# A change to a kernel

A Trainium2 kernel in raw Bass. Each change is traced through the code before it is run; then its result is given, and at the end why.

## The inputs

From the reference program:

~~~python
D_MODEL = 1024
BATCH = 1
SEQ = 1024
DEPTH = 1
DEC_BATCH = 8
DEC_SEQ = 4
PAST_LEN = 512
PAGE_SIZE = 128
N_META = 16
MIX_WIDTH = D_MODEL
POOL_WIDTH = MIX_WIDTH // 2
POOL_WINDOWS = (2, 4, 8, 16)
POOL_GROUP = POOL_WIDTH // len(POOL_WINDOWS)
POOL_HIST = max(POOL_WINDOWS) - 1
ATTN_WIDTH = MIX_WIDTH - POOL_WIDTH
HEAD_DIM = 64
N_HEADS = ATTN_WIDTH // HEAD_DIM
SB_BLOCK = 128
SB_BIAS_HI = -2.0
SB_BIAS_LO = -9.0
N_GROUPS = 4
EXPERTS_PER_GROUP = 8
N_EXPERTS = N_GROUPS * EXPERTS_PER_GROUP
TOP_K = 2
D_EXPERT = D_MODEL // 2
MOE_BLOCK = 64
EPS = 1e-6
kernel_name = 'hymba_pool_stickbreak_hmoe_step'
_drawn_inputs = setup_inputs
def setup_inputs(seed: int = 0) -> dict:
    key = jax.random.key(seed)
    ks = jax.random.split(key, 24)
    f32 = jnp.float32
    n_pages = PAST_LEN // PAGE_SIZE
    n_used = DEC_BATCH * n_pages
    n_phys = n_used + n_used // 4
    nrm = lambda k, shape, s: jax.random.normal(k, shape, f32) * s
    page_table = jax.random.permutation(ks[5], n_phys)[:n_used].reshape(DEC_BATCH, n_pages).astype(jnp.int32)
    sb_bias = jnp.broadcast_to(jnp.linspace(SB_BIAS_HI, SB_BIAS_LO, N_HEADS, dtype=f32), (DEPTH, N_HEADS)) + nrm(ks[20], (DEPTH, N_HEADS), 0.05)
    return {
        'x_prompt': nrm(ks[0], (BATCH, SEQ, D_MODEL), 1.0),
        'x_sample': nrm(ks[1], (DEC_BATCH, DEC_SEQ, D_MODEL), 1.0),
        'cache_k': nrm(ks[2], (DEPTH, n_phys, PAGE_SIZE, N_HEADS, HEAD_DIM), 1.0),
        'cache_v': nrm(ks[3], (DEPTH, n_phys, PAGE_SIZE, N_HEADS, HEAD_DIM), 1.0),
        'state_pool': nrm(ks[4], (DEPTH, DEC_BATCH, POOL_HIST, POOL_WIDTH), 1.0),
        'page_table': page_table,
        'meta_tokens': nrm(ks[6], (N_META, D_MODEL), 1.0),
        'norm_mix': 1.0 + nrm(ks[7], (DEPTH, D_MODEL), 0.02),
        'w_in': nrm(ks[8], (DEPTH, D_MODEL, POOL_WIDTH + 3 * ATTN_WIDTH), D_MODEL ** -0.5),
        'g_q': 1.0 + nrm(ks[9], (DEPTH, HEAD_DIM), 0.02),
        'g_k': 1.0 + nrm(ks[10], (DEPTH, HEAD_DIM), 0.02),
        'sb_bias': sb_bias,
        'w_pool': nrm(ks[11], (DEPTH, len(POOL_WINDOWS), POOL_GROUP, POOL_GROUP), POOL_GROUP ** -0.5),
        'pool_scale': 1.0 + nrm(ks[12], (DEPTH, POOL_WIDTH), 0.02),
        'w_out': nrm(ks[13], (DEPTH, MIX_WIDTH, D_MODEL), MIX_WIDTH ** -0.5),
        'norm_ffn': 1.0 + nrm(ks[14], (DEPTH, D_MODEL), 0.02),
        'w_group': nrm(ks[15], (DEPTH, D_MODEL, N_GROUPS), D_MODEL ** -0.5),
        'w_expert': nrm(ks[16], (DEPTH, D_MODEL, N_EXPERTS), D_MODEL ** -0.5),
        'w_gate': nrm(ks[17], (DEPTH, N_EXPERTS, D_MODEL, D_EXPERT), D_MODEL ** -0.5),
        'w_up': nrm(ks[18], (DEPTH, N_EXPERTS, D_MODEL, D_EXPERT), D_MODEL ** -0.5),
        'w_down': nrm(ks[19], (DEPTH, N_EXPERTS, D_EXPERT, D_MODEL), D_EXPERT ** -0.5),
    }
def setup_inputs(seed=0):
    import zlib
    import numpy as np
    out = dict(_drawn_inputs(seed))
    spreads = {}
    factors = {'g_q': 23.775, 'pool_scale': 2.938, 'norm_ffn': 3.341}
    for name, (base, spread) in spreads.items():
        noise = np.random.default_rng([zlib.crc32(name.encode()), seed]).standard_normal(out[name].shape)
        drawn = base * np.exp(spread * noise) if base else spread * noise
        out[name] = __import__('jax').numpy.asarray(drawn.astype(out[name].dtype))
    for name, factor in factors.items():
        out[name] = (out[name] * factor).astype(out[name].dtype)
    return out
~~~

## The kernel

This version passes the check below. Parts that the changes do not touch are left out, as marked.

~~~python
import math
import concourse.bass as bass
from concourse import mybir
F32 = mybir.dt.float32
F32R = mybir.dt.float32r
I32 = mybir.dt.int32
U32 = mybir.dt.uint32
ACT = mybir.ActivationFunctionType
ALU = mybir.AluOpType
AXX = mybir.AxisListType.X
P = 128
D = 1024
KT = D // P
SEQ, META = 1024, 16
TP = SEQ + META
DB, DS = 8, 4
# ... lines 17 to 19 left out
ROWS = [min(P, T - P * t) for t in range(NT)]
LAST = NT - 1
TAILP = TP - P * LAST
H, HD = 8, 64
HP = H // 2
PW = 512
AW = H * HD
# ... lines 27 to 29 left out
PAST, PAGE = 512, 128
NPG = PAST // PAGE
EPS = 1e-6
CG = 256
NK = TP
SQ = 4
# ... lines 36 to 58 left out
        self.eng, self.sem, self.n = eng, sem, 0
# ... lines 60 to 68 left out
def hybrid_step(nc, x_prompt, x_sample, cache_k, cache_v, state_pool, page_table, meta_tokens,
                norm_mix, w_in, g_q, g_k, sb_bias, w_pool, pool_scale, w_out, norm_ffn,
                w_group, w_expert, w_gate, w_up, w_down,
                y_all, k_all, v_all, pool_p, pool_s):
    base = 16512
    end = 229344
    def place(name, shape, dtype, at):
        size = 4
        for n in shape[1:]:
            size *= n
        size = -(-size // 32) * 32
        assert base <= at and at + size <= end, (name, at, size, end)
        return nc.alloc_sbuf_tensor_at(name, shape, dtype, offset=at), at + size
# ... lines 82 to 86 left out
    for i in range(2):
        for lst, nm, dt in ((w_raw, "w_raw", F32), (w_hi, "w_hi", F32R), (w_lo, "w_lo", F32R)):
            tns, at = place(f"{nm}{i}", [P, KT, CG], dt, at)
# ... lines 90 to 100 left out
    vv, at_m = place("vv", [P, NT, AW], F32, at)
    xt = []
    at = at_m
# ... lines 104 to 109 left out
    for i in range(2):
        tns, at = place(f"sq{i}", [P, CG], F32, at)
        sq.append(tns)
    for i in range(NKN):
        tns, at = place(f"kn{i}", [P, CG], F32, at)
# ... lines 115 to 133 left out
    smp_mask, at = place("smp_mask", [P, DB // SQ, ROWS[-1]], F32, at)
# ... lines 135 to 140 left out
    pt_sb, at = place("pt_sb", [1, DB * NPG], I32, at)
    at_u = at
    u_ext, at = place("u_ext", [P, NG, 16 + TP], F32, at_m)
# ... lines 144 to 150 left out
    wsum, at = [], at_u
# ... lines 152 to 154 left out
    NVS = 4
    v_up = [place(f"v_up{i}", [P, AW], F32, at_u + 4 * AW * i)[0] for i in range(NVS)]
    unseen, at = place("unseen", [P, NK], F32, at_w)
    qz, at = place("qz", [P, HP, DB, 32], F32, at)
    dv_tail, at = place("dv_tail", [TAILP, AW], F32, at)
    o_sb, at = place("o_sb", [P, AW], F32, at)
    NARROW = 4 * P
# ... lines 162 to 166 left out
    for i in range(2):
        at_sum.append(at)
        tns, at = place(f"qsum{i}", [P, 2, NT, P], F32, at)
        qT_sum.append(tns)
    assert at <= at_q, (at, at_q)
    smp_keep, at = place("smp_keep", [P, NKS + 1], F32, at_keep[0] + 8 * NARROW)
    assert at <= at_keep[1]
    smp_w, at = place("smp_w", [P, NKS], F32, at_keep[1] + 8 * NARROW)
    assert at <= at_sum[0]
    smp_wT, at = place("smp_wT", [P, NPG + 1, P], F32, at_sum[0] + 4 * NARROW)
    assert at <= at_sum[1]
    slot = 4 * PAGE * SQ * NPG
    at_k = [at_u, at_m + 512]
    pgk = [place(f"pgk{i}", [PAGE, SQ, NPG, P], F32, at_k[i])[0] for i in range(2)]
# ... lines 181 to 196 stand in the diff
            tns, at = place(f"{nm}{n}", [P, KT, OCOLS[n][1]], F32R, at)
            lst.append(tns)
    assert at <= at_q
    assert at_m + 512 + 2 * w_part <= at_c and at_e + 2 * w_part <= at_m + 512
    size = 4 * KT * F
    at_cat, at_wo, at_xm = [[at + size * j for j in range(n)] for at, n in ((at_x, 4), (at_w, 3), (at_q, 3))]
    at_ring = [at_cat[0], at_cat[1], at_xm[0], at_cat[2], at_xm[1]] + at_wo + [at_cat[3], at_xm[2]]
    NWS = len(at_ring)
    w_ring = [place(f"w_ring{n}", [P, KT, F], F32, at)[0] for n, at in enumerate(at_ring)]
    assert 3 * size == 6 * 8 * KT * P
    assert at_w + 3 * size <= at_q and at_q + 3 * size <= at_e + size
    xg, xeT, yo = [], [], []
    at = at_e + size
    for i in range(2):
# ... lines 211 to 223 left out
    hT, at = place("hT", [P, FT, CAP], F32, at_u)
    sgl, at = place("sgl", [CAP, F], F32, at)
    hid, at = place("hid", [CAP, F], F32, at)
    gffn, at = place("gffn", [P, D], F32, at_u)
    nT = [place(f"nT{i}", [P, KT, P], F32, at_e + 4 * D * i)[0] for i in range(2)]
    junk2, at = place("junk2", [P, D], F32, at_e + 8 * D)
    assert at <= at_e + size
# ... lines 231 to 240 left out
    (before, ones, io_row, io4, io8, jt, tok, prow, gmx, goh, gex, gw, oh, mx, gt, rk, tr, rsum, eb, bsum) = table(at_a, at_ss, (
        ("before", [P, P], F32), ("ones", [P, P], F32), ("io_row", [P, P], F32), ("io4", [P, NGRP], F32),
        ("io8", [P, EPG], F32), ("jt", [P, OVMAX], F32), ("tok", [P, NT], F32), ("prow", [P, 1], F32), ("gmx", [P, NT], F32),
        ("goh", [P, NT, NGRP], F32), ("gex", [P, NT, NGRP], F32), ("gw", [P, NT], F32), ("oh", [P, 2, NT, EPG], F32),
        ("mx", [P, 2, NT], F32), ("gt", [P, 2, NT], F32), ("rk", [P, 2, NT], F32), ("tr", [P, 2, NT], F32),
        ("rsum", [P, NT], F32), ("eb", [P, NT, NE], F32), ("bsum", [P, NT, NE], F32)))
# ... lines 247 to 257 left out
    bank = nc.alloc_psum_tensor("bank", [P, 8, 512], F32)
# ... lines 259 to 262 left out
    def proj_ps(s):
        return bank[:, 2 + s % 4, 0:CG]
    def head_ps(s):
        return bank[:, 6 + s % 2, 0:2 * P].rearrange("p (c n) -> p c n", n=P)
    Z_PAST, Z_NEW, O_SMP = 1, 3, 3
# ... lines 268 to 273 left out
    o_smp_ps = bank[:, O_SMP, :]
# ... lines 275 to 280 left out
    TAIL = units.index((LAST, 0))
    def o_ps(t):
        return bank[:, 6 + tiles.index(t) % 2, :].rearrange("p (c n) -> p c n", n=P)
    def width(u):
        return P * (units[u][0] + 1) if u != TAIL else TP
    def last_unit(t):
        return max(u for u in range(NU) if units[u][0] == t)
    def scored(u):
        return u + 1 if u < TAIL else u + 4
# ... lines 290 to 295 left out
    def groups(u):
        full = width(u) // P
        found = []
        for c in range(0, full, 4):
            n = min(4, full - c)
            found += [[(0, c, n), (1, c, n)]] if n <= 2 else [[(0, c, n)], [(1, c, n)]]
        if u == TAIL:
            found.append([(0, LAST, 1), (1, LAST, 1)])
        return found
    NSG = DB // SQ
    NKEY = NSG * HP
    NARROW_FROM = min(u for u in range(NU) if width(u) <= NARROW and u > TAIL)
    def key_turn(k):
# ... lines 309 to 314 stand in the diff
        n = i - pool_from
        return n if 0 <= n < len(pool_slots) else None
    def pool_count(n):
        return sum(len(pieces) for pieces in pool_slots[:n + 1])
    ring = []
    for i in range(NU + 2):
        for k in range(NKEY):
# ... lines 322 to 330 stand in the diff
    ring_at = {what: n for n, (what, _) in enumerate(ring)}
    def freed_by(n):
        eng = ring[n][1]
        return eng, len([1 for _, e in ring[:n + 1] if e == eng])
    def turned(*what):
        return ring_at[what] + 1
    def copied(*what):
        return freed_by(ring_at[what])[1]
    def smp_out(part, g, rows):
        lo = TAILP + SQ * DS * g
        return cat_tail[rows, part, HP:KT, lo:lo + SQ * DS].rearrange("p c (b j) -> p b c j", j=DS)
    SMP_STEP = P - 2 * DS
    def smp_in(n, half, rows):
        v = bank[rows, 4 + n % 2, 0:HP * SMP_STEP].rearrange("p (c n) -> p c n", n=SMP_STEP)
        wide = bank[rows, 4 + n % 2, :].rearrange("p (c b e) -> p b c e", c=HP, e=32)
        return wide[:, 0:SQ, :, DS * half:DS * half + DS]
    def sem(name):
        return nc.alloc_semaphore(name)
# ... lines 349 to 386 left out
    s_vup = [sem(f"v_shifted_loaded{i}") for i in range(NVS)]
# ... lines 388 to 394 left out
    s_zp = sem("sample_past_scores")
    s_sg = sem("keep_ready")
    s_sgn = sem("sample_new_keep")
    s_sgp = sem("sample_past_keep")
    s_p = sem("products_ready")
    s_am = sem("sample_weights_ready")
    s_t = sem("banks_transposed")
    s_te = sem("banks_copied_by_act")
    s_td = sem("banks_copied_by_dve")
    s_ava = sem("even_head_summed")
    s_avb = sem("odd_head_summed")
    s_avs = sem("sample_values_summed")
    s_os = sem("sample_o_copied")
    s_oh = sem("o_hi_ready")
# ... lines 409 to 415 stand in the diff
    s_wol = sem("w_out_lo_ready")
    s_xr = [sem(f"residual_loaded{t}") for t in range(NT)]
    s_wo = sem("w_out_product")
    s_xm = sem("residual_added")
    s_wr = sem("router_weights_loaded")
    s_tbl = sem("router_tables_ready")
    s_zr = sem("zero_rows_ready")
    s_ssq2 = sem("sumsq2_ready")
    s_ms2 = sem("meansq2_ready")
    s_rms2 = sem("rms2_ready")
    s_n2 = sem("ffn_normed")
    s_n2T = sem("ffn_transposed")
    s_n2c = sem("ffn_copied")
# ... lines 429 to 462 left out
    first_col = {"u": 0, "q": PW, "k": PW + AW, "v": PW + 2 * AW}
# ... lines 464 to 484 left out
    def tile_done(t):
        return wsteps.index((NO - 1, t)) + 1
# ... lines 487 to 503 left out
    k_scr = nc.dram_tensor("k_scr", [DB, NPG, PAGE, AW], F32).ap()
    v_scr = nc.dram_tensor("v_scr", [DB, NPG, PAGE, AW], F32).ap()
# ... lines 506 to 543 left out
    def loaded(b, i, j):
# ... lines 545 to 567 left out
    with nc.allow_non_contiguous_dma(reason="small vectors and broadcasts"), blk as block:
        @block.sync
        def _(sp):
# ... lines 571 to 583 left out
            def load_w(n, k=slice(0, KT)):
                kind, half = order[n]
                c = first_col[kind] + half * CG
                if n >= 2:
                    sp.wait_ge(s_whi, n)
                    sp.wait_ge(s_wlo, n)
                loaded = s_hld if k.stop < KT else s_wld[n % 2]
                sp.dma_start(w_raw[n % 2][:, k, :], w_in_v[:, k, c:c + CG]).then_inc(loaded, 16)
            def copy_page(n):
                src, dst = ((cache_k, k_scr), (cache_v, v_scr))[n // (DB * NPG)]
                b, j = n // NPG % DB, n % NPG
                page = sp.value_load(pt_sb[0:1, b * NPG + j:b * NPG + j + 1], min_val=0, max_val=cache_k.shape[0] - 1)
                sp.dma_start(dst[b, j].rearrange("(a p) d -> a p d", a=1),
                             src[bass.ds(page, 1), :, :, :].rearrange("a p h d -> a p (h d)")).then_inc(s_cp, 16)
            def load_v_up(t):
                if t >= NVS:
# ... lines 600 to 606 stand in the diff
                    sp.dma_start(dst[0:TAILP, :], v_all[P * t - 1:TP - 1, :]).then_inc(loaded, 16)
            load_x(0)
            sp.dma_start(gmix[:, :], norm_mix.to_broadcast([P, D])).then_inc(s_const, 16)
            load_w(0, slice(0, KT // 2))
            load_x(1)
            load_w(0, slice(KT // 2, KT))
            load_x(2)
            load_w(1)
            load_x(3)
            sp.dma_start(gq_bc[:, :], g_q.to_broadcast([P, HD])).then_inc(s_gain, 16)
            sp.dma_start(gk_bc[:, :], g_k.to_broadcast([P, HD])).then_inc(s_gain, 16)
            sp.dma_start(pt_sb[:, :], page_table.rearrange("(a b) j -> a (b j)", a=1)).then_inc(s_pt, 16)
            sp.wait_ge(s_pt, 16)
            for s in range(NS):
# ... lines 621 to 630 left out
                if kind == "v":
                    sp.wait_ge(s_v, s + 1)
                    sp.dma_start(v_all[row0(t):row0(t) + r, half * CG:half * CG + CG],
                                 vv[0:r, t, half * CG:half * CG + CG]).then_inc(s_vst, 16)
                elif kind == "k":
                    m = s - NV
                    sp.wait_ge(s_kn, m + 1)
                    sp.dma_start(k_all[row0(t):row0(t) + r, half * CG:half * CG + CG],
                                 kn[m % NKN][0:r, :]).then_inc(s_kst[m % NKN], 16)
                if s == NV:
# ... lines 641 to 645 left out
                    for out, src in consts:
                        sp.dma_start(out, src).then_inc(s_cst2, 16)
# ... lines 648 to 652 left out
                    copy_page(s - PAGE_FROM)
            for n in range(NS - PAGE_FROM, 2 * DB * NPG):
                copy_page(n)
            sp.wait_ge(s_ur, 2)
            sp.dma_start(pool_p, up_rows[TAILP - HIST:TAILP, :]).then_inc(s_ust, 16)
            sp.dma_start(u_scr, us_rows[:, :]).then_inc(s_uscr, 16)
            sp.dma_start(pool_s[:, 0:HIST - DS, :], state_pool[:, DS:HIST, :]).then_inc(s_ust, 16)
            sp.wait_ge(s_cp, 16 * 2 * DB * NPG)
            def load_keys(k):
                g, hp = k // HP, k % HP
                if k >= 2:
                    sp.wait_ge(s_t, turned("keys", k - 2, SQ - 1))
                for b in range(SQ):
                    src = k_scr[SQ * g + b].rearrange("j p f -> p j f")[:, :, P * hp:P * hp + P]
# ... lines 667 to 676 stand in the diff
            sp.wait_ge(s_d, NG)
            load_keys(0)
# ... lines 679 to 700 stand in the diff
            for t in tiles:
                lo = P * t - META
                if t == 0:
                    sp.dma_start(xmid[0:META, 0, :], meta_tokens).then_inc(s_xr[t], 16)
                    sp.dma_start(xmid[META:P, 0, :], x_prompt[0, 0:P - META, :]).then_inc(s_xr[t], 16)
                elif t < LAST:
                    sp.dma_start(xmid[:, t, :], x_prompt[0, lo:lo + P, :]).then_inc(s_xr[t], 32)
                else:
                    sp.dma_start(xmid[0:TAILP, t, :], x_prompt[0, lo:SEQ, :]).then_inc(s_xr[t], 16)
# ... lines 710 to 716 stand in the diff
            sp.dma_start(w_r[:, :, 0:NGRP], w_group.rearrange("(p kt) e -> p kt e", p=P)).then_inc(s_wr, 16)
            sp.dma_start(w_r[:, :, NGRP:NGRP + NE], w_expert.rearrange("(p kt) e -> p kt e", p=P)).then_inc(s_wr, 16)
            def load_half(j, e, b, i, half):
                part = (gate_v, up_v, down_v)[j][slice(e, e + 1) if type(e) is int else bass.ds(e, 1)].rearrange("a p k f -> (a p) k f")
                dst = weights_of(b, i, j)
                h = dst.shape[1] // 2
                k = slice(h * half, h * half + h)
                sp.dma_start(dst[:, k, :], part[:, k, :]).then_inc(s_wl[slot_of(b, i, j)][half], 16)
            def load_part(q):
                b, j = parts[q]
                for half in range(2):
                    free_part(q, half)
                    load_half(j, b, b, b % 2, half)
            def free_part(q, half):
# ... lines 731 to 793 left out
        def _(pool):
            chain = Chain(pool, s_pool)
            chain.link(pool.memset(one_col[:, :], 1.0))
            chain.link(pool.memset(ident[:, :], 1.0))
            pool.affine_select(out=ident[:, :], in_=ident[:, :], compare_op=ALU.is_equal, fill=0.0, base=0,
                               pattern=[[-1, P]], channel_multiplier=1).then_inc(s_ident, 1)
            chain.link(pool.memset(tail_mask[:, :], 0.0))
            for j in range(4):
                part = tail_mask[32 * j:32 * j + 32, :]
                chain.link(pool.affine_select(out=part, in_=part, compare_op=ALU.is_gt, fill=1.0, base=0,
                                              pattern=[[-1, TAILP]], channel_multiplier=1))
            chain.link(pool.memset(v_up[0][0:1, :], 0.0))
            chain.link(pool.iota(pint[:, 0:1], [[0, 1]], base=0, channel_multiplier=1))
            chain.link(pool.iota(col48[:, :], [[1, ROWS[-1]]], base=0, channel_multiplier=0,
                                 allow_small_or_imprecise_dtypes=True))
            pool.iota(rcnt[:, :], [[1, 16]], base=1, channel_multiplier=0,
                      allow_small_or_imprecise_dtypes=True).then_inc(s_mask, 1)
            def v_step(t):
                pool.wait_ge(s_vup[t % NVS], 16 * (t // NVS + 1))
                rows = slice(0, P if t < LAST else TAILP)
                out = vv[:, t, :] if t < LAST else dv_tail[:, :]
                pool.tensor_tensor(out, vv[rows, t, :], v_up[t % NVS][rows, :], ALU.subtract).then_inc(s_dv, 1)
            for t in range(LAST):
                v_step(t)
            pool.wait_ge(s_kn, NQK)
            pool.wait_ge(s_kt, NQK)
            pool.wait_ge(s_xT, NT)
            for i in range(NKN):
                pool.wait_ge(s_kst[i], 16 * len([m for m in range(2 * NT) if m % NKN == i]))
            chain.link(pool.memset(u_ext[:, :, 0:16], 0.0))
            pool.memset(es[:, :, :, 0:1], 0.0).then_inc(s_pad, 1)
            pool.wait_ge(s_pr, ends[6])
            pool.wait_ge(s_wlo, 8)
            chain.link(pool.memset(unseen[:, :], 0.0))
            pool.affine_select(out=unseen[:, NK - P:NK], in_=unseen[:, NK - P:NK], compare_op=ALU.is_gt, fill=1.0,
# ... lines 829 to 833 left out
            def diff(g):
# ... lines 835 to 837 left out
                src, n = u_ext[:, g, :], 1
                srcs = es[:, g, :, :]
                k = 0
                while n < w:
                    dst, dsts = wsum[k % 2], wsmall[k % 2]
                    chain.done(pool.tensor_tensor(dst[:, 2 * n - 1:16 + TP], src[:, 2 * n - 1:16 + TP],
                                                  src[:, n - 1:16 + TP - n], ALU.add))
# ... lines 845 to 847 left out
                    src, srcs, n, k = dst, dsts, 2 * n, k + 1
                u, lo = u_ext[:, g, 16:16 + TP], PIECES[2][0]
                sums = src[:, 16:16 + TP]
                tail = d_tail[:, g, TAILP:TAILP + TS].rearrange("p (b j) -> p b j", j=DS)
                chain.done(pool.tensor_tensor(sums[:, 0:w - 1], sums[:, 0:w - 1], rcnt[:, 0:w - 1], ALU.mult))
                chain.done(pool.tensor_scalar(sums[:, w - 1:TP], sums[:, w - 1:TP], 1.0 / w, None, ALU.mult))
                chain.done(pool.tensor_scalar(tail, srcs[:, :, 16:20], 1.0 / w, None, ALU.mult))
                chain.settle()
                chain.done(pool.tensor_tensor(d_tail[:, g, 0:TAILP], sums[:, lo:TP], u[:, lo:TP], ALU.subtract))
                chain.done(pool.tensor_tensor(tail, tail, es[:, g, :, 16:20], ALU.subtract))
                chain.settle()
                pool.tensor_tensor(u[:, 0:lo], sums[:, 0:lo], u[:, 0:lo], ALU.subtract).then_inc(s_d, 1)
                pool.wait_ge(s_d, g + 1)
# ... lines 861 to 866 stand in the diff
            chain.link(pool.memset(ones[:, :], 1.0))
            chain.link(pool.memset(before[:, :], 1.0))
            chain.link(pool.affine_select(out=before[:, :], in_=before[:, :], compare_op=ALU.is_gt, fill=0.0,
                                          base=0, pattern=[[1, P]], channel_multiplier=-1))
            for out, pattern, first, mult in ((tok[:, :], [[P, NT]], -T, 1), (io4[:, :], [[1, NGRP]], -NGRP, 0),
                                              (io8[:, :], [[1, EPG]], -EPG, 0), (io_row[:, :], [[1, P]], 0, 0),
                                              (jt[:, :], [[CAP, OVMAX]], CAP, 0)):
                chain.link(pool.iota(out, pattern, base=first, channel_multiplier=mult,
                                     allow_small_or_imprecise_dtypes=True))
            pool.iota(prow[:, :], [[0, 1]], base=T, channel_multiplier=1,
                      allow_small_or_imprecise_dtypes=True).then_inc(s_tbl, 1)
            def rows_named(b, further):
                return (tab[:, b:b + 1] if b < NE else further[b % 2][:, 0:1]).bitcast(U32)
# ... lines 880 to 925 left out
        def _(act):
# ... lines 927 to 970 left out
            for s in range(NS + 4):
# ... lines 972 to 976 left out
                if s < NV:
# ... lines 978 to 980 left out
                    act.activation(vv[0:r, t, half * CG:half * CG + CG], proj_ps(s)[0:r, :], ACT.Copy).then_inc(s_v, 1)
# ... lines 982 to 995 left out
                if 4 <= m < NQK + 4:
# ... lines 997 to 999 left out
                    dst = qT if kind == "q" else kT
                    act.activation(dst[:, 2 * half:2 * half + 2, row0(t):row0(t) + r],
                                   head_ps(m - 4)[:, :, 0:r], ACT.Copy).then_inc(s_ke, 1)
            def keep_head(u, a):
# ... lines 1004 to 1009 left out
                if u >= 2:
                    act.wait_ge(s_t, turned("sum", u - 2, len(groups(u - 2)) - 1))
                if u == TAIL:
# ... lines 1013 to 1051 left out
            def keep_past(g):
                act.wait_ge(s_zp, HP * SQ * (g + 1))
# ... lines 1054 to 1057 left out
            def copy_keys(k, j):
                n = ring_at["keys", k, j]
                act.wait_ge(s_t, turned("keys", k, j))
                if k >= 2:
                    act.wait_ge(s_zp, SQ * (k - 1))
                act.activation(kTs[k % 2][:, j, :], bank[:, 4 + n % 2, :], ACT.Copy).then_inc(s_te, 1)
            def copy_sample_weights(g):
                for j in range(2):
                    n = ring_at["weights", g, j]
                    act.wait_ge(s_t, turned("weights", g, j))
                    if g >= 1:
                        act.wait_ge(s_avs, SQ * NPG * g)
                    if j == 0:
                        act.activation(smp_wT[:, 0:NPG, :], t_ps(n), ACT.Copy).then_inc(s_te, 1)
                    else:
                        act.activation(smp_wT[0:ROWS[-1], NPG, :], t_ps(n)[0:ROWS[-1], 0, :], ACT.Copy).then_inc(s_te, 1)
            def copy_sample_o(g):
                act.wait_ge(s_avs, SQ * NPG * (g + 1))
                if g >= 1:
                    act.wait_ge(s_t, turned("smp", g - 1))
                act.activation(o_sb[:, :], o_smp_ps, ACT.Copy).then_inc(s_os, 1)
            def hi_sample(g):
                n = ring_at["smp", g]
                act.wait_ge(s_t, turned("smp", g))
# ... lines 1082 to 1085 left out
            def pooling_hi(n):
                act.wait_ge(s_cst2, 16 * NCONST)
                act.wait_ge(s_pm, pool_count(n))
                for g, piece in pool_slots[n]:
                    src = pool_ps(g, piece)
                    if piece < 2:
                        last = act.activation(cat[:, 4 * piece:4 * piece + 4, HI, g, :], src.rearrange("p (t n) -> p t n", n=P),
                                              ACT.Copy, scale=pscale[:, g:g + 1])
                    else:
                        last = act.activation(cat_tail[:, HI, g, :], src[:, 0:ROWS[-1]], ACT.Copy, scale=pscale[:, g:g + 1])
                last.then_inc(s_ph, 1)
            def copy_sums(u):
                for j, group in enumerate(groups(u)):
                    n = ring_at["sum", u, j]
                    act.wait_ge(s_t, turned("sum", u, j))
# ... lines 1101 to 1104 left out
                        act.wait_ge(s_avb, u - 1)
                    a, c, many = group[0]
                    keys = P if c < LAST else TAILP
                    src = t_ps(n)[0:keys, 0:many * len(group), :]
                    dst = qT_sum[u % 2][0:keys, a, c:c + many, :]
                    if len(group) == 2:
                        src = src.rearrange("p (a c) n -> p a c n", a=2)
                        dst = qT_sum[u % 2][0:keys, :, c:c + many, :]
                    act.activation(dst, src, ACT.Identity, bias=one_col[0:keys, 0:1], scale=-1.0).then_inc(s_te, 1)
            def hi_o(t):
                act.wait_ge(s_ava, last_unit(t) + 1)
                act.wait_ge(s_avb, last_unit(t) + 1)
                r = P if t < LAST else TAILP
                act.activation(cat_tile(HI, t)[:, HP:KT, 0:r], o_ps(t)[:, :, 0:r], ACT.Copy).then_inc(s_oh, 1)
# ... lines 1119 to 1125 stand in the diff
                act.activation(wo_hi[n][:, :, :], wo_raw[n][:, :, :], ACT.Copy).then_inc(s_woh, 1)
            for i in range(NU + 3):
                for g in range(NSG):
                    if i == key_turn(HP * g) + 2:
                        keep_new(g)
                    if i == smp_turn(g):
                        keep_past(g)
                if 0 < i < NU:
                    keep_head(i, 0)
                for k in range(NKEY):
                    if i == key_turn(k):
                        copy_keys(k, 0)
                if 0 < i < NU:
                    keep_head(i, 1)
                for k in range(NKEY):
# ... lines 1141 to 1149 stand in the diff
                if 2 <= i < NU + 2 and i - 2 == last_unit(units[i - 2][0]):
                    hi_o(units[i - 2][0])
# ... lines 1152 to 1160 stand in the diff
            def exps(q):
                lo, hi = BATCHES[q]
                act.wait_ge(s_gx, 2 * q + 1)
                act.activation(gex[:, lo:hi, :], gex[:, lo:hi, :], ACT.Exp).then_inc(s_ge, 1)
                act.wait_ge(s_gx, 2 * q + 2)
                act.activation(gt[:, 1, lo:hi], gt[:, 1, lo:hi], ACT.Exp).then_inc(s_ge, 1)
            for t in range(NT + 1):
                if t >= 1:
                    i, r = t - 1, ROWS[t - 1]
                    act.wait_ge(s_n2T, i + 1)
                    if i >= 2:
                        act.wait_ge(s_lgp, i - 1)
                    act.activation(nT[i % 2][:, :, 0:r], norm_ps(i)[:, :, 0:r], ACT.Copy).then_inc(s_n2c, 1)
                if t < NT:
# ... lines 1175 to 1229 left out
        def _(dve):
# ... lines 1231 to 1315 left out
            for g in range(NSG):
                chain.link(dve.tensor_scalar(pflt[:, 3:4], pflt[:, 1:2], float(DS), float(TAILP + DS * SQ * g), ALU.mult, ALU.add))
# ... lines 1318 to 1332 left out
            def pool_lo(n):
                dve.wait_ge(s_ph, n + 1)
                for g, piece in pool_slots[n]:
                    src = pool_ps(g, piece)
                    if piece < 2:
                        src = src.rearrange("p (t n) -> p t n", n=P)
                        hi, lo = [cat[:, 4 * piece:4 * piece + 4, part, g, :] for part in (HI, LO)]
                    else:
                        src = src[:, 0:ROWS[-1]]
                        hi, lo = [cat_tail[:, part, g, :] for part in (HI, LO)]
                    dve.scalar_tensor_tensor(out=lo, in0=src, scalar=pscale[:, g:g + 1], in1=hi.bitcast(F32),
# ... lines 1344 to 1354 left out
            def multiply(u, a):
# ... lines 1356 to 1361 left out
                if u == TAIL:
# ... lines 1363 to 1366 left out
            def sample_weights(g):
# ... lines 1368 to 1375 left out
                if g >= 1:
                    dve.wait_ge(s_t, turned("weights", g - 1, 1))
                dve.tensor_tensor(smp_w[:, :], smp_keep[:, 1:NKS + 1], smp_keep[:, 0:NKS], ALU.subtract).then_inc(s_am, 1)
            def copy_keys(k, j):
                n = ring_at["keys", k, j]
                dve.wait_ge(s_t, turned("keys", k, j))
                if k >= 2:
                    dve.wait_ge(s_zp, SQ * (k - 1))
                dve.tensor_copy(kTs[k % 2][:, j, :], bank[:, 4 + n % 2, :]).then_inc(s_td, 1)
# ... lines 1385 to 1390 left out
                                             smp_out(HI, g, rows).bitcast(F32), ALU.subtract)
                    if half == 0:
                        chain.link(last)
                last.then_inc(s_td, 1)
            def lo_o(t):
                r = P if t < LAST else TAILP
                dve.wait_ge(s_oh, tiles.index(t) + 1)
                dve.tensor_tensor(cat_tile(LO, t)[:, HP:KT, 0:r], o_ps(t)[:, :, 0:r],
                                  cat_tile(HI, t)[:, HP:KT, 0:r].bitcast(F32), ALU.subtract).then_inc(s_ol, 1)
            def split_out_lo(n):
                dve.wait_ge(s_woh, n + 1)
                dve.tensor_tensor(wo_lo[n][:, :, :], wo_raw[n][:, :, :], wo_hi[n][:, :, :].bitcast(F32),
                                  ALU.subtract).then_inc(s_wol, 1)
# ... lines 1404 to 1410 stand in the diff
                        copy_keys(k, 1)
                if i < NU:
                    multiply(i, 0)
                for k in range(NKEY):
                    if i == key_turn(k):
                        copy_keys(k, 3)
                if i < NU:
                    multiply(i, 1)
# ... lines 1419 to 1429 stand in the diff
            def over(ap, n):
                return ap.rearrange("p (x a) -> p x a", x=1).to_broadcast([ap.shape[0], n, ap.shape[1]])
            def first_best(out, best, least, values, steps_, tiles_, n):
                chain.link(dve.reduce_max(best, values, axis=AXX))
                chain.link(dve.tensor_tensor(out, values, wide(best, n), ALU.is_equal))
                chain.link(dve.tensor_tensor(out, out, over(steps_[:, :], tiles_), ALU.mult))
                chain.link(dve.tensor_reduce(least, out, axis=AXX, op=ALU.min))
                chain.link(dve.tensor_tensor(out, over(steps_[:, :], tiles_), wide(least, n), ALU.is_equal))
            def by_group(ap):
                return ap.rearrange("p t (g x) -> p t g x", x=1).to_broadcast([P, ap.shape[1], NGRP, EPG])
            def by_expert(ap):
                return ap.rearrange("p t (x e) -> p t x e", x=1).to_broadcast([P, ap.shape[1], NGRP, EPG])
            def mark(q):
# ... lines 1443 to 1515 left out
            for s, (n, t) in enumerate(wsteps):
# ... lines 1517 to 1523 left out
                dst = xmid[0:r, t, lo:lo + cols]
                dve.tensor_tensor(dst, out_ps(s)[0:r, :], dst, ALU.add).then_inc(s_xm, 1)
                if n == NO - 1:
# ... lines 1527 to 1642 left out
        def _(pe):
# ... lines 1644 to 1732 left out
            def scores(u):
# ... lines 1734 to 1740 left out
                if u != TAIL:
# ... lines 1742 to 1760 left out
            def past_keys(k):
                hp = k % HP
                pe.wait_ge(s_kld[k % 2], 16 * SQ * (k // 2 + 1))
                for b in range(SQ):
                    n = ring_at["keys", k, b]
                    free_bank(n)
                    for j in range(NPG):
                        last = pe.transpose(t_ps(n)[:, j, :], pgk[k % 2][:, b, j, :], ident[:, :])
                    last.then_inc(s_t, 1)
            def new_scores(g):
# ... lines 1771 to 1774 left out
                for hp in range(HP):
                    last = pe.matmul(z_new_ps, qz[:, hp, SQ * g:SQ * g + SQ, :].rearrange("p b e -> p (b e)"),
                                     kT[:, hp, row0(LAST):T], start=(hp == 0), stop=(hp == HP - 1))
                last.then_inc(s_zn, 1)
            def past_scores(k):
                g, hp = k // HP, k % HP
                pe.wait_ge(s_te, copied("keys", k, SQ - 2))
                pe.wait_ge(s_td, copied("keys", k, SQ - 1))
                if hp == 0 and g >= 1:
                    pe.wait_ge(s_sgp, g)
                for b in range(SQ):
                    rows = slice(32 * b, 32 * b + 32)
                    pe.matmul(z_past_ps[rows, :], qz[:, hp, SQ * g + b, :], kTs[k % 2][:, b, :],
                              start=(hp == 0), stop=(hp == HP - 1)).then_inc(s_zp, 1)
            def transpose_sample(g):
                pe.wait_ge(s_am, g + 1)
                n = ring_at["weights", g, 0]
                free_bank(n)
                for c in range(NPG):
                    last = pe.transpose(t_ps(n)[:, c, :], smp_w[:, P * c:P * c + P], ident[:, :])
                last.then_inc(s_t, 1)
                n = ring_at["weights", g, 1]
                free_bank(n)
                pe.transpose(t_ps(n)[0:ROWS[-1], 0, :], smp_w[:, PAST:NKS], ident[:, :]).then_inc(s_t, 1)
            def sum_sample(g, pages):
                if 0 in pages:
                    pe.wait_ge(s_te, copied("weights", g, 1))
                    if g >= 1:
                        pe.wait_ge(s_os, g)
# ... lines 1804 to 1813 stand in the diff
                pe.wait_ge(s_os, g + 1)
                free_bank(n)
                for c in range(HP):
                    last = pe.transpose(bank[:, 4 + n % 2, c * SMP_STEP:c * SMP_STEP + P], o_sb[:, c * P:(c + 1) * P],
                                        ident[:, :])
                last.then_inc(s_t, 1)
            def transpose_sums(u, js):
                for j, group in enumerate(groups(u)):
                    if j in js:
                        n = ring_at["sum", u, j]
                        free_bank(n)
                        pe.wait_ge(s_p, 2 * u + 1 + group[-1][0])
                        k = 0
                        for a, c, many in group:
                            for i in range(c, c + many):
                                keys = P if i < LAST else TAILP
                                last = pe.transpose(t_ps(n)[0:keys, k, :], keep_of(u, a)[:, P * i:P * i + keys],
                                                    ident[:, :])
                                k += 1
                        last.then_inc(s_t, 1)
            def sum_values(u, part):
# ... lines 1835 to 1848 left out
                for c, keys in (ch[0:half], ch[half:])[part]:
                    if u != TAIL:
# ... lines 1851 to 1854 left out
                    for p, a, h in pairs:
                        rows = slice(64 * a, 64 * a + 64)
                        head = 2 * p + a
                        v = (dv_tail if c == LAST else vv[:, c, :])[0:keys, HD * head:HD * head + HD]
                        if u != TAIL:
                            x, n = qT_sum[u % 2][0:keys, a, c, :], P
                        else:
                            x, n = qT_sum[u % 2][0:keys, h // 4, c, 32 * (h % 4):32 * (h % 4) + TAILP], TAILP
                        last = pe.matmul(o_ps(t)[rows, p, 0:n], v, x, start=(c == 0 and (u != TAIL or p == 0)),
                                         stop=(c == ch[-1][0]), skip_group_check=True)
                        if c == ch[-1][0] and (u != TAIL or p == HP - 1):
                            last.then_inc((s_ava, s_avb)[a], 1)
            def out_product(s):
                n, t = wsteps[s]
                r = ROWS[t]
                if s == 0:
                    pe.wait_ge(s_sg, 2 * NU)
                    pe.wait_ge(s_td, copied("smp", NSG - 1))
# ... lines 1873 to 1875 left out
                if s == [m for m, _ in wsteps].index(n):
                    pe.wait_ge(s_woh, n + 1)
                    pe.wait_ge(s_wol, n + 1)
                if bank_free(s):
                    pe.wait_ge(s_xm, bank_free(s))
                for k in range(KT):
                    for j, (a, b) in enumerate(((HI, wo_hi), (HI, wo_lo), (LO, wo_hi))):
# ... lines 1883 to 1899 left out
                if i % 3 == 0 and i > 0:
                    transpose_u(i // 3 - 1)
            scores(0)
            project_u(NUS - 1)
            transpose_u(NG - 1)
            for i in range(NU + 2):
                if 0 < i < NU:
                    scores(i)
                for k in range(NKEY):
                    if i == key_turn(k):
                        past_keys(k)
                    if i == key_turn(k) + 1:
                        if k % HP == 0:
# ... lines 1913 to 1925 stand in the diff
                if 2 <= i < NU + 2:
                    sum_values(i - 2, 0)
                if 1 <= i <= NU:
                    transpose_sums(i - 1, range(0, 2))
                if 2 <= i < NU + 2:
                    sum_values(i - 2, 1)
                if 1 <= i <= NU:
                    transpose_sums(i - 1, range(2, 9))
                if pool_slot(i) is not None:
                    pooling_products(pool_slot(i))
            def logits(t):
                r = ROWS[t]
                pe.wait_ge(s_n2c, t + 1)
# ... lines 1939 to 1978 left out
            for s in range(2, len(wsteps)):
# ... lines 1980 to 1983 left out
                if n == NO - 1 and t >= 1:
# ... lines 1985 to 2006 left out
            def gate_up_product(b, i, half):
# ... lines 2008 to 2012 left out
                for j in range(2):
                    pe.wait_ge(s_wl[slot_of(b, i, j)][half], loaded(b, i, j))
# ... lines 2015 to 2036 left out
            def down_product(b, i):
# ... lines 2038 to 2041 left out
                for ft in range(FT):
                    if ft % 2 == 0:
                        pe.wait_ge(s_wl[slot_of(b, i, 2)][ft // 2], loaded(b, i, 2))
# ... lines 2045 to 2096 left out
_OUTS = {"y_all": (NY, D), "k_all": (T, AW), "v_all": (T, AW), "pool_p": (HIST, PW), "pool_s": (DB, HIST, PW)}
# ... lines 2098 to 2119 left out
~~~

## The check

Each version is built for the chip and then run in the instruction-level simulator with its race detector on. The run must end, and the outputs must be finite and agree with the reference within bounds. A version can fail by a data race, a semaphore race, a deadlock, NaN or inf, wrong values, a read of memory that it has not written, or a refusal by the build. The simulator fills memory that was never written with NaN and refuses most reads of bytes that still belong to an earlier tile.

## Change 1, to the kernel above

~~~diff
--- before.py
+++ after.py
@@ -181,16 +181,17 @@
     pgv = [place("pgv0", [PAGE, SQ, AW], F32, at_m + 512 + slot)[0], vv[:, NPG:NPG + SQ, :]]
     assert at_m + 512 + 2 * slot <= at_m + 4 * NG * (16 + TP) and NARROW == P * NPG
     kTs = [x[:, :, NARROW:NARROW + PAST] for x in (qT, kT)]
+    pgv += [place("pgv2", [PAGE, SQ, AW], F32, at_k[0])[0], pgv[0], kTs[0], kTs[1], pgv[1], pgv[0]]
     w_r, at = place("w_r", [P, KT, NGRP + NE], F32, at_u + 4 * D)
     lg, at_b = place("lg", [P, NT, NGRP + NE], F32, at)
     xmid, at_e = place("xmid", [P, NT, D], F32, at_q)
     w_part = 4 * KT * CG
     OCOLS = [(0, CG), (CG, 2 * CG), (3 * CG, CG)]
     NO = len(OCOLS)
-    at_o = [at_m + 512, at_e, at_m + 512]
+    at_o = [at_m + 512, at_e, at_m + 512 + w_part]
     wo_raw = [place(f"wo_raw{n}", [P, KT, OCOLS[n][1]], F32, at_o[n])[0] for n in range(NO)]
-    wo_hi = [place("wo_hi0", [P, KT, CG], F32R, at_m + 512 + w_part)[0]]
-    wo_lo = [place("wo_lo0", [P, KT, CG], F32R, at_u)[0]]
+    wo_hi = [place("wo_hi0", [P, KT, CG], F32R, at_u)[0]]
+    wo_lo = [place("wo_lo0", [P, KT, CG], F32R, at_o[0])[0]]
     at = at_w
     for n in range(1, NO):
         for lst, nm in ((wo_hi, "wo_hi"), (wo_lo, "wo_lo")):
@@ -309,6 +310,8 @@
         return NARROW_FROM + k
     def smp_turn(g):
         return key_turn(HP * g + HP - 1) + 2
+    TURNED, SUMMED, SUMMED_2, O_TURNED = 2, 3, 5, 6
+    SPREAD = TAIL + 6
     pool_slots = [[(g, piece)] for g in range(NG) for piece in range(2)] + [[(g, 2) for g in range(NG)]]
     pool_from = last_unit(LAST) + 3
     def pool_slot(i):
@@ -322,9 +325,9 @@
             if i == key_turn(k):
                 ring += [(("keys", k, j), "act" if j % 2 == 0 else "dve") for j in range(SQ)]
         for g in range(NSG):
-            if i == smp_turn(g) + 1:
+            if i == smp_turn(g) + TURNED:
                 ring += [(("weights", g, j), "act") for j in range(2)]
-            if i == smp_turn(g) + 4:
+            if i == smp_turn(g) + O_TURNED:
                 ring += [(("smp", g), "dve")]
         if 1 <= i <= NU:
             ring += [(("sum", i - 1, j), "act") for j in range(len(groups(i - 1)))]
@@ -409,7 +412,7 @@
     s_ol = sem("o_lo_ready")
     s_osh = sem("sample_o_hi_ready")
     s_kld = [sem(f"k_pages_loaded{i}") for i in range(2)]
-    s_vld = [sem(f"v_pages_loaded{i}") for i in range(2)]
+    s_vld = [sem(f"v_pages_loaded{i}") for i in range(NPG)]
     s_qz = sem("q_spread")
     s_wold = [sem(f"w_out_loaded{n}") for n in range(NO)]
     s_woh = sem("w_out_hi_ready")
@@ -600,7 +603,8 @@
                     sp.wait_ge(s_dv, t - NVS + 1)
                 dst, loaded = v_up[t % NVS], s_vup[t % NVS]
                 if t == 0:
-                    sp.dma_start(dst[1:P, :], v_all[0:P - 1, :]).then_inc(loaded, 16)
+                    sp.dma_start(dst[1:16, :], v_all[0:15, :]).then_inc(loaded, 8 * 2)
+                    sp.dma_start(dst[16:P, :], v_all[15:P - 1, :]).then_inc(loaded, 16)
                 elif t < LAST:
                     sp.dma_start(dst[:, :], v_all[P * t - 1:P * t + P - 1, :]).then_inc(loaded, 16)
                 else:
@@ -667,10 +671,8 @@
                     sp.dma_start(pgk[k % 2][:, b, :, :], src).then_inc(s_kld[k % 2], 16)
             def load_values(n):
                 g, c = n // NPG, n % NPG
-                if n >= 2:
-                    sp.wait_ge(s_avs, SQ * (n - 1))
                 src = v_scr[SQ * g:SQ * g + SQ, c].rearrange("b p f -> p b f")
-                sp.dma_start(pgv[n % 2][:, :, :], src).then_inc(s_vld[n % 2], 16)
+                sp.dma_start(pgv[n][:, :, :], src).then_inc(s_vld[n % NPG], 16)
             sp.wait_ge(s_uscr, 16)
             sp.dma_start(pool_s[:, HIST - DS:HIST, :],
                          u_scr.rearrange("(b s) w -> b s w", s=DS)).then_inc(s_ust, 16)
@@ -679,22 +681,33 @@
             sp.wait_ge(s_pm, NUS)
             load_keys(1)
             load_values(0)
+            for k in range(2, 4):
+                load_keys(k)
             sp.wait_ge(s_ava, NARROW_FROM)
             sp.wait_ge(s_avb, NARROW_FROM)
             load_values(1)
-            for k in range(2, NKEY):
+            for k in range(4, NKEY):
                 load_keys(k)
+            sp.wait_ge(s_t, turned("keys", NKEY - 2, SQ - 1))
+            load_values(2)
+            sp.wait_ge(s_avs, SQ)
+            load_values(3)
+            sp.wait_ge(s_zp, SQ * (NKEY - 1))
+            load_values(4)
+            sp.wait_ge(s_zp, SQ * NKEY)
+            sp.wait_ge(s_avs, SQ * 2)
+            load_values(5)
             sp.wait_ge(s_t, turned("keys", NKEY - 1, SQ - 1))
-            for n in range(2, NPG):
-                load_values(n)
             def load_w_out(n):
                 lo, cols = OCOLS[n]
                 sp.dma_start(wo_raw[n][:, :, :], w_out_v[:, :, lo:lo + cols]).then_inc(s_wold[n], 16)
             sp.wait_ge(s_cst2, 16 * NCONST)
             sp.wait_ge(s_ust, 48)
             load_w_out(0)
-            for n in range(NPG, NSG * NPG):
-                load_values(n)
+            sp.wait_ge(s_avs, SQ * 3)
+            load_values(6)
+            sp.wait_ge(s_avs, SQ * 4)
+            load_values(7)
             sp.wait_ge(s_ava, NU)
             sp.wait_ge(s_avb, NU)
             load_w_out(1)
@@ -710,7 +723,7 @@
                     sp.dma_start(xmid[TAILP:TAILP + TS, t, :],
                                  x_sample.rearrange("b s d -> (b s) d")).then_inc(s_xr[t], 16)
                 if t == tiles[1]:
-                    sp.wait_ge(s_wol, 1)
+                    sp.wait_ge(s_avs, SQ * NPG * NSG)
                     load_w_out(2)
             sp.wait_ge(s_wo, NT)
             sp.dma_start(gffn[:, :], norm_ffn.to_broadcast([P, D])).then_inc(s_wr, 16)
@@ -861,6 +874,7 @@
             for g in range(NG):
                 diff(g)
             pool.wait_ge(s_wo, NT)
+            pool.wait_ge(s_wol, NO)
             pool.memset(lg[:, LAST, :], 0.0).then_inc(s_zr, 1)
             pool.memset(zrow[:, :], 0.0).then_inc(s_zr, 1)
             pool.wait_ge(s_zr, 2)
@@ -1119,7 +1133,7 @@
             def split_out_hi(n):
                 act.wait_ge(s_wold[n], 16)
                 if n == 0:
-                    act.wait_ge(s_avs, SQ * NPG * NSG)
+                    act.wait_ge(s_avs, SQ * 3)
                 elif n == 1:
                     act.wait_ge(s_ava, NU)
                     act.wait_ge(s_avb, NU)
@@ -1141,9 +1155,9 @@
                     if i == key_turn(k):
                         copy_keys(k, 2)
                 for g in range(NSG):
-                    if i == smp_turn(g) + 1:
+                    if i == smp_turn(g) + TURNED:
                         copy_sample_weights(g)
-                    if i == smp_turn(g) + 4:
+                    if i == smp_turn(g) + O_TURNED:
                         hi_sample(g)
                 if 1 <= i <= NU:
                     copy_sums(i - 1)
@@ -1152,9 +1166,9 @@
                 if pool_slot(i) is not None:
                     pooling_hi(pool_slot(i))
                 for g in range(NSG):
-                    if i == smp_turn(g) + 3:
+                    if i == smp_turn(g) + SUMMED_2:
                         copy_sample_o(g)
-                if i == smp_turn(NSG - 1) + 4:
+                if i == smp_turn(NSG - 1) + 2:
                     split_out_hi(0)
             for n in range(1, NO):
                 split_out_hi(n)
@@ -1404,7 +1418,7 @@
             for i in range(NU + 3):
                 if pool_slot(i - 1) is not None:
                     pool_lo(pool_slot(i - 1))
-                if i == TAIL + 1:
+                if i == SPREAD:
                     spread_queries()
                 for k in range(NKEY):
                     if i == key_turn(k):
@@ -1419,11 +1433,11 @@
                 for g in range(NSG):
                     if i == smp_turn(g):
                         sample_weights(g)
-                    if i == smp_turn(g) + 4:
+                    if i == smp_turn(g) + O_TURNED:
                         lo_sample(g)
                 if 2 <= i < NU + 2 and i - 2 == last_unit(units[i - 2][0]):
                     lo_o(units[i - 2][0])
-                if i == smp_turn(NSG - 1) + 4:
+                if i == smp_turn(NSG - 1) + 2:
                     split_out_lo(0)
             def wide(ap, n):
                 return ap.rearrange("p (a x) -> p a x", x=1).to_broadcast([ap.shape[0], ap.shape[1], n])
@@ -1804,10 +1818,10 @@
                     pe.matmul(o_smp_ps, smp_wT[0:ROWS[-1], NPG, :], vv[0:ROWS[-1], LAST, :], start=True, stop=False)
                 for c in pages:
                     n = NPG * g + c
-                    pe.wait_ge(s_vld[n % 2], 16 * (n // 2 + 1))
+                    pe.wait_ge(s_vld[c], 16 * (g + 1))
                     for b in range(SQ):
                         rows = slice(32 * b, 32 * b + 32)
-                        pe.matmul(o_smp_ps[rows, :], smp_wT[:, c, rows], pgv[n % 2][:, b, :],
+                        pe.matmul(o_smp_ps[rows, :], smp_wT[:, c, rows], pgv[n][:, b, :],
                                   start=False, stop=(c == NPG - 1)).then_inc(s_avs, 1)
             def transpose_sample_o(g):
                 n = ring_at["smp", g]
@@ -1913,13 +1927,13 @@
                             new_scores(k // HP)
                         past_scores(k)
                 for g in range(NSG):
-                    if i == smp_turn(g) + 1:
+                    if i == smp_turn(g) + TURNED:
                         transpose_sample(g)
-                    if i == smp_turn(g) + 2:
+                    if i == smp_turn(g) + SUMMED:
                         sum_sample(g, (0, 1))
-                    if i == smp_turn(g) + 3:
+                    if i == smp_turn(g) + SUMMED_2:
                         sum_sample(g, (2, 3))
-                    if i == smp_turn(g) + 4:
+                    if i == smp_turn(g) + O_TURNED:
                         transpose_sample_o(g)
                 if i >= NU:
                     out_product(i - NU)
~~~

### Trace

1. Hunks in order.
   - Placement: `pgv` grows to eight entries: pgv0, `vv[:, 4:8]`, pgv2 at `at_k[0]`=`at_u`, pgv0, `kTs[0]`, `kTs[1]`, `vv[:, 4:8]`, pgv0. `wo_raw2` moves to `at_m+512+w_part`, `wo_hi0` to `at_u`, `wo_lo0` to `at_o[0]`=`at_m+512`.
   - Turn constants TURNED 2, SUMMED 3, SUMMED_2 5, O_TURNED 6, SPREAD = TAIL+6. The ring slots move to match.
   - `s_vld`: four semaphores instead of two.
   - `load_v_up(0)`: two DMAs, each adding 16 to `loaded`.
   - `load_values` loses its wait; the SP order is rewritten.
   - `load_w_out(2)` waits on `s_avs` 32 instead of `s_wol` 1.
   - Pool adds `wait_ge(s_wol, NO)`.
   - ACT `split_out_hi(0)` waits `s_avs` 12 and moves to `smp_turn(1)+2`; DVE `split_out_lo(0)` moves likewise.
   - PE: moved turns, new `s_vld` wait.

2. `wo_lo0` lies at `at_o[0]`, and `wo_raw[0]` lies at `at_o[0]` too. Is this an overlap? `wo_raw0` is [P, 8, 256] fp32, 8192 bytes, and `wo_lo0` is the same size. The DVE runs `tensor_tensor(wo_lo[0], wo_raw[0], wo_hi[0], subtract)`: an in-place subtract with out equal to in0, element for element. A two-source op has no 2-port mode by the Trainium skill's VectorE page, so the halves are not split. ACT's read of `wo_raw0` precedes through `dve.wait_ge(s_woh, 1)`. No hazard; fp32r as output against fp32 input has equal element size, and the subtract already wrote fp32r before.

3. The first DMA of the page-value sequence on `v_up` is different: `load_v_up(0)`. The two transfers now give `s_vup[0]` 16 each, so 32 in all. Pool's `v_step(t)` waits `16 * (t // NVS + 1)`.
   - t=0: `wait_ge(s_vup[0], 16)`. Two DMAs in flight add 32.
   - t=4: wait 32, reached without the load of t=4.
   - t=8 is LAST (TP=1040, 8 full tiles, TAILP=16): wait 48, with 64 reached in the end.
   Does any printed line compensate? `8 * 2` is 16. The hunk changes no wait in `v_step`, and `v_step` is printed in whole.

4. The t=0 wait by counts. The first DMA moves rows 1 to 15 (15 partitions), the second 112 partitions. Per the Trainium skill's DMA page, two DMAs in flight sharing one semaphore can fill a wait before either has wholly landed: engine increments mix, and a HWDGE queue posts the unused engines' share at once. So `s_vup[0] >= 16` can pass with rows 16 to 127 not yet written. Pool then reads `v_up[0][rows, :]` with `rows = slice(0, P)`. Nothing else stands before the read: `chain.link(pool.memset(v_up[0][0:1, :], 0.0))` covers row 0 only, and `s_vup` is the only load wait in `v_step`. Issue order on SP gives no completion order.

5. Could the omitted start of `load_v_up` hold these back? Lines 600 to 602 contain the `t >= NVS` branch, whose visible end is `sp.wait_ge(s_dv, t - NVS + 1)`. A wait there acts before the issue of t=4, and says nothing to Pool. At t=4, SP waits `s_dv` 1, and Pool waits `s_vup[0]` 32, which the two t=0 DMAs meet alone. Pool would then read slot 0 for t=4 while the load of tile 4 is in flight or not begun. That is a second unordered access on the same cause. Value effect: t=4 could subtract tile 0's shifted rows.

6. What class does this fall into? At t=0, the wait for 16 can be met by increments of either DMA, and the order of those two is not fixed: the increments that meet the wait differ. At the same time the read of `v_up[0]` rows 16 on is not ordered after the second DMA. A detector that looks at the semaphore at the time of increment and wait sees two unordered increments of 16 against a wait of 16; one that tracks memory sees a DMA write against Pool's read. Which report comes first is to be weighed at the end.

7. The remaining value loads. Load 0 to pgv0 is unchanged. Load 1 is unchanged. Load 2 to pgv2 at `at_k[0]`, the place of `pgk0`: SP waits `turned("keys", 6, 3)`, key 6 being the last user of pgk[0] (NKEY=8). PE transposes of that key are done, which closes it. Load 3 to pgv0 waits `s_avs` 4, page 0's four products: closed. Load 4 to `kTs[0]` waits `s_zp` 28: keys 0 to 6, the last even key's scores, closed. Load 5 to `kTs[1]` waits `s_zp` 32, closed by key 7.

8. Load 6 to `vv[:, 4:8]` waits `s_avs` 12 where page 1 used it (8): closed. Load 7 to pgv0 waits 16, page 3's end: closed. Semaphore `s_vld[c]`: n=c and n=c+4 add 16 each, waited as 16(g+1). Load 4 on `s_vld[0]` may be in flight only after load 0 was consumed? Load 4 follows `s_avs` 4 in SP order, which needs load 0 done. Load 5 follows `s_avs` 8, load 6 follows 12, load 7 follows 16, so each earlier load has been awaited by PE.

9. Does SP deadlock? SP waits `s_avs` 4 before load 3. Page 0 and page 1 sums come at smp_turn(0)+3, needing loads 0 and 1, both earlier. Load 3 needs page 0 only; page 2 and 3 sums at +5. `s_zp` 32 needs key 7, at key_turn(7)+1 = NARROW_FROM+8; smp_turn(0)=NARROW_FROM+5, so +3 is also NARROW_FROM+8, and +5 is two turns later, after key 7. The past scores of key 7 come ahead of the sum in that turn. No cycle in the printed lines.

10. `split_out_hi(0)` writes `wo_hi0` at `at_u`, pgv2's bytes, after `s_avs` 12 (pages 0 to 2): closed. `wo_raw0` at `at_m+512` is the place of pgk1, and load_w_out(0) stands behind `turned("keys", 7, 3)`. `split_out_hi(0)` at smp_turn(1)+2 = NARROW_FROM+11 follows page 2's sum at +10. `wo_raw2` at `at_m+512+w_part` now awaits `s_avs` 32, so pgv0's readers are done. `lg` and `w_r` at `at_u + 4*D` = 4096 to some 8192 bytes can meet `wo_hi0`; `s_wo` NT covers products of group 0.

11. Ranking. The fault of steps 3 to 5 depends on nothing later and occurs at the first `v_step`, long before the reordered value pages. The increments of the two t=0 DMAs on `s_vup[0]` are concurrent on every schedule, and Pool's wait for 16 can be met by either: that is certain, whereas the stale or unwritten read turns on timing. The forecast is a semaphore race on `v_shifted_loaded0`, with a data race on `v_up[0]` as the nearest alternative.

Verdict before the run: it fails with a semaphore race (chance of passing: 4 in 100).

### Result

The version failed with a semaphore race.

~~~text
SemaphoreRace: Pool (I-1875) waits for semaphore $143 v_shifted_loaded0 >= 16, which can be met by SP (I-461) (incremented it to 16) and also by SP (I-462) (incremented it to 32): on hardware the wait may pass after either.
~~~

## Trying a fix

Step 3 found it: I-461 and I-462 are the two DMAs of `load_v_up(0)`, each adding 16 to `v_shifted_loaded0`, while `v_step(0)` waits for 16. Every wait on slot 0 must count the extra 16, thus 32, 48 and 64 for tiles 0, 4 and 8.

~~~diff
--- before.py
+++ after.py
@@ -823,5 +823,5 @@
                       allow_small_or_imprecise_dtypes=True).then_inc(s_mask, 1)
             def v_step(t):
-                pool.wait_ge(s_vup[t % NVS], 16 * (t // NVS + 1))
+                pool.wait_ge(s_vup[t % NVS], 16 * (t // NVS + (2 if t % NVS == 0 else 1)))
                 rows = slice(0, P if t < LAST else TAILP)
                 out = vv[:, t, :] if t < LAST else dv_tail[:, :]
~~~

The wait for 32 needs both transfers of tile 0. Load 4 follows `s_dv` 1, hence follows that wait, and 48 then needs load 4; load 8 brings 64. Slots 1 to 3 keep their counts, so no wait asks too much. The remaining risks are a left-out wait on this semaphore and a fault in the moved value pages, hidden so far because the run stopped early; steps 7 to 10 find none there. Chance of passing: 88 in 100.

The patched version passed the check.

The run confirms that waits of 32, 48 and 64 on slot 0 remove the race and that the moved value pages pass with them in the simulator; the patched version was not run on a chip. This cures the fault: each wait counts every load issued on the slot so far. Both parts of the split load stay, and no order beyond what the reads need is added. The calls of `load_v_up`, and any `v_step(LAST)`, stand on left-out lines.

## Why change 1 failed

An increment that a wait did not count, but that could meet it in place of a counted one, is safe only when it is ordered after the wait or after the increments that the wait counted. Two DMAs issued in sequence give neither order: by the Trainium skill's DMA page, their completions mix on a shared semaphore. Before the change one DMA filled slot 0 at t=0, so the old count was exact.

On a chip the values could be wrong (not run): Pool could read rows of `v_up[0]` before they land, and at t=4 its wait of 32 could already be covered by the t=0 loads.

The trace in hindsight. The forecast was right, by the true cause. Steps 3 and 4 decided it. Step 5's t=4 fault is real in the code; the patched version waits for 48 there, so it lacks it.

Step 3 is false in "the page-value sequence on `v_up`": `load_v_up` reads `v_all`, while the pages go to `pgv`. Step 5 is false in "the omitted start of `load_v_up`": `if t >= NVS:` is printed in the kernel, and its body, line 600, stands in the diff. Step 10 is false in "4096 to some 8192 bytes": `w_r` takes 1152 and `lg` 1296, ending 6544 bytes after `at_u`.

Step 10's use of `s_wo` rests on left-out lines, as its increments are not printed. The patched version's pass settles the doubts over the moved value loads in the simulator only.

To carry over. When one load is split into two DMAs that share a semaphore, recount the waits on that semaphore, including the turns that reuse the slot: a wait that guards a whole load must count all increments up to and including that load.
